# A change to a kernel

A Trainium2 kernel in raw Bass. Each change is traced through the code before it is run; then its result is given, and at the end why.

## The inputs

From the reference program:

~~~python
D_MODEL = 1024
BATCH = 1
SEQ = 512
DEPTH = 1
D_CONV = D_MODEL // 2
CONV_WIDTH = 31
M_INNER = D_MODEL // 2
M_HEADS = 4
M_HEAD_DIM = M_INNER // M_HEADS
QK_CONV_WIDTH = 4
CHUNK = 64
N_GROUPS = 4
E_PER_GROUP = 8
N_EXPERTS = N_GROUPS * E_PER_GROUP
TOP_K = 2
D_EXPERT = D_MODEL // 2
EXPERT_ROWS = 128
RMS_EPS = 1e-6
LN_EPS = 1e-5
IN_WIDTHS = (D_CONV, D_CONV, M_INNER, M_INNER, M_INNER, M_INNER, M_HEADS, M_HEADS, D_MODEL, D_MODEL)
D_IN = 2 * D_CONV + 4 * M_INNER + 2 * M_HEADS + 2 * D_MODEL
DEPTH_2 = 2
N_A_LAYERS = DEPTH_2 // 2
N_B_LAYERS = DEPTH_2 - N_A_LAYERS
A_HEADS = 8
A_DK = 128
A_DV = 128
A_CONV = 4
A_CHUNK = 64
A_QK = A_HEADS * A_DK
A_V = A_HEADS * A_DV
A_IN = 2 * A_QK + 2 * A_V + 2 * A_HEADS
B_HEADS = 16
B_KV_HEADS = 4
B_GROUP = B_HEADS // B_KV_HEADS
B_DH = 64
B_WINDOW = 128
B_BLOCK = 128
FFN_DIM = 2816
FFN_CONV = 3
EPS = 1e-6
_drawn_inputs = setup_inputs
def setup_inputs(seed=0):
    out = dict(first_inputs(seed))
    for name, value in second_inputs(seed + 1).items():
        if name != "x":
            out[name + "_2"] = value
    return out
def setup_inputs(seed=0):
    import zlib
    import numpy as np
    out = dict(_drawn_inputs(seed))
    spreads = {}
    factors = {'g_norm1': 6.671,
     'conv_dw_b': 5.256,
     'conv_ln_g': 8.0,
     'conv_ln_b': 6.669,
     'qk_conv_b': 7.338,
     'm_norm_g': 8.0,
     'g_norm2': 3.239,
     'b_rg': 8.0,
     'b_re': 8.0,
     'kv_norm_2': 3.631,
     'kv_b_2': 3.668,
     'b_norm_2': 6.147,
     'b_b_q_2': 8.0,
     'b_b_o_2': 9.834,
     'f_conv_b_2': 2.992,
     'b_sinks_2': 7.7}
    for name, (base, spread) in spreads.items():
        noise = np.random.default_rng([zlib.crc32(name.encode()), seed]).standard_normal(out[name].shape)
        drawn = base * np.exp(spread * noise) if base else spread * noise
        out[name] = __import__('jax').numpy.asarray(drawn.astype(out[name].dtype))
    for name, factor in factors.items():
        out[name] = (out[name] * factor).astype(out[name].dtype)
    return out
~~~

## The kernel

This version passes the check below. Parts that the changes do not touch are left out, as marked.

~~~python
from contextlib import ExitStack
import numpy as np
import concourse.bass as bass
from concourse import mybir
ALU = mybir.AluOpType
ACT = mybir.ActivationFunctionType
AX = mybir.AxisListType.X
F32 = mybir.dt.float32
F32R = mybir.dt.float32r
I32 = mybir.dt.int32
P = 128
D = 1024
T = 512
KD = D // P
NT = T // P
NEG = -1.0e30
DC = 512
CT = DC // P
TAPS = 31
QTAPS = 4
MH = 4
E = 32
NG = 4
EPG = 8
NB = 2 * T // P + E
DH = 8
LEVELS = 7
AH = 16
HD = 64
KVH = 4
FF = 2816
FT = FF // P
FU = 11
VECS = [("c", 8), ("b_ada", 48), ("g_norm1", 8), ("conv_dw_w", TAPS * 4), ("conv_dw_b", 4), ("conv_ln_g", 4),
# ... lines 35 to 37 left out
VOFF, NVEC = {}, 0
# ... lines 39 to 41 left out
ROWS = [("b_router", NG + E), ("a_gate", 2 * DH), ("kv_b_v", 256), ("sinks", AH)]
ROFF, NROW = {}, 0
# ... lines 44 to 46 left out
CONSTS = [("ident", P), ("ones", P), ("after", P), ("tri_strict", P), ("tri_incl", P),
          ("iota4", NG), ("iota8", EPG), ("iotab", NB)]
COFF, NCST = {}, 0
# ... lines 50 to 56 left out
UNITS = UNITS1 + UNITS2
NU1, NU = len(UNITS1), len(UNITS)
UIDX = {n: i for i, n in enumerate(UNITS)}
GROUPS = ([([f"in{i}"], "A") for i in range(10)] + [(["conv_out"], "D")] * 2 + [(["m_out"], "D")] * 2
# ... lines 61 to 66 left out
TILE_DONE, UNIT_USED, EMPTIED = [], {}, []
# ... lines 68 to 79 left out
def tile_done(u, j):
    if UNITS[u] == "kv" and j == 2:
        j = 3
    return UNIT_USED[UNITS[NU1 - 1]] + 4 * (u - NU1) + j + 1
def split_count(u, j):
    return 4 * (u - NU1) + j + 1
def build(nc, xt_in, wada, wall, wexp, w_if, w_router, w_ab, vecs, rows, b_if, cst_in, ints, att_bias, levels_in, out_t):
    f_tok = nc.dram_tensor("h2_tokens", [T, D], F32, kind="Internal").ap()
    y_asg = nc.dram_tensor("y_assignments", [2 * T, D], F32, kind="Internal").ap()
    slots = nc.dram_tensor("slot_table", [(NB + 2) * P, 2], I32, kind="Internal").ap()
    ctx = ExitStack()
    with ctx:
        def sb(name, shape, dt=F32):
            return ctx.enter_context(nc.sbuf_tensor(name, shape, dt))
        sems = {}
        def S(name):
            if name not in sems:
                sems[name] = ctx.enter_context(nc.semaphore(name))
            return sems[name]
        PS = ctx.enter_context(nc.psum_tensor("PS", [P, 8, 512], F32))
        with ExitStack() as views:
            def view(name, *dims):
                return views.enter_context(nc.sbuf_tensor(name, [P, *dims], F32R))
# ... lines 103 to 111 left out
        A = sb("A", [P, 59, 512])
# ... lines 113 to 118 left out
        eps = sb("eps", [P, 4])
# ... lines 120 to 122 left out
        def V(name, i=0, n=1):
            return vec[:, VOFF[name] + i:VOFF[name] + i + n]
        def C(name):
            w = dict(CONSTS)[name]
            return cst[:, COFF[name]:COFF[name] + w]
        def R(name):
            w = dict(ROWS)[name]
            return row[:, ROFF[name]:ROFF[name] + w]
        ident, ones = C("ident"), C("ones")
# ... lines 132 to 142 left out
        def carve(*dims):
            n = int(np.prod(dims))
            v = A[:, 48:59, :].rearrange("p a b -> p (a b)")[:, used_r[0]:used_r[0] + n]
            used_r[0] += n
            if len(dims) == 2:
                return v.rearrange("p (a b) -> p a b", b=dims[1])
            if len(dims) == 3:
                return v.rearrange("p (a b c) -> p a b c", b=dims[1], c=dims[2])
            return v
        lg = carve(NT, NG + E)
        rs = [carve(NT) for _ in range(14)]
# ... lines 154 to 163 left out
        ab = sb("ab", [P, NT, 2 * DH])
        dl = [sb(f"dl{i}", [P, NT, DH]) for i in range(6)]
        glast = sb("glast", [P, DH])
        sm = [sb(f"sm{i}", [P, 2, 8]) for i in range(4)]
        moe_w = [[ring[:, 0], ring[:, 1], A[:, 0:8]], [A[:, 8:16], A[:, 16:24], A[:, 24:32]]]
        xg = [A[:, 32 + 2 * j:34 + 2 * j, :] for j in range(2)]
        xgT = [A[:, 36 + 2 * j:38 + 2 * j, :] for j in range(2)]
        hid = [A[:, 40 + j, :] for j in range(2)]
        hidT = [A[:, 42 + j, :] for j in range(2)]
        yb = [A[:, 44 + 2 * j:46 + 2 * j, :] for j in range(2)]
        PAIRS_MIN = 2 * T // T * (T // P) // 2
        PAIRS_MAX = NB // 2
        def rwait(eng, sem, value):
            eng.wait_ge(sem, value)
            eng.sem_inc(S("waits"), 1)
        def pairs(eng):
            eng.wait_ge(S("blocks"), 1)
            return eng.value_load(blki[0:1, NB:NB + 1], min_val=PAIRS_MIN, max_val=PAIRS_MAX)
        block = ctx.enter_context(nc.Block())
        def freed(eng, g):
            if g >= 0:
                e, n = EMPTIED[g]
                eng.wait_ge(S({"A": "ev_act", "D": "ev_dve", "X": "xt"}[e]), n)
        def hidden_hi(t):
            if t < 13:
                return top_r[:, t, :]
            return h_r[:, t - 13, :] if t < 21 else h_hi_r[:, 0, :]
        def ada_sums(a):
            return A[:, 52 + a if a < 4 else 12 + a, :]
        def unit_slot(name):
            return UIDX[name] % 2
        def unit_here(eng, name):
            u = UIDX[name]
            eng.wait_ge(S(f"unit{u % 2}"), 16 * (u // 2 + 1))
        @block.sync
        def _(sp):
# ... lines 200 to 209 left out
            def load_ada(a):
                if a >= 2:
                    sp.wait_ge(S("ada_used"), a - 1)
                sp.dma_start(A[:, 24 + 8 * (a % 2):32 + 8 * (a % 2), :], wada[a]).then_inc(S(f"ada{a % 2}"), 16)
# ... lines 214 to 227 left out
            sp.wait_ge(S("f_tok"), 16 * NT)
            def expert(b, j, part):
                e = sp.value_load(blki[0:1, bass.ds(b, 1)], min_val=0, max_val=E - 1)
                return wexp[bass.ds(e, 1), part].rearrange("a p k n -> p (a k) n")
            order = [(0, 0), (0, 1), (1, 0), (1, 1), (0, 2), (1, 2)]
            for j, part in order:
                if j == 1 and part < 2:
                    sp.wait_ge(S(f"w0{part}"), 16)
                sp.dma_start(moe_w[j][part], expert(j, j, part)).then_inc(S(f"w{j}{part}"), 16)
            with sp.Fori(1, n) as i:
                for j, part in order:
                    rwait(sp, S("m_dn" if part == 2 else "m_gu"), 2 * i + j - 1)
                    sp.dma_start(moe_w[j][part], expert(2 * i + j, j, part)).then_inc(S(f"w{j}{part}"), 16)
            for j in range(2):
                rwait(sp, S(f"sc{j}"), 16 * n + 16 * NT)
            rwait(sp, S("m_dn"), 2 * n)
            for t in range(NT):
                sp.dma_start(A[:, 4 * t:4 * t + 4, :], y_asg.rearrange("(t p c) d -> t p (c d)", p=P, c=2)[t]).then_inc(S("y2"), 16)
            for u in range(NU1, NU1 + 2):
                sp.dma_start(ring[:, u % 2], wall[u]).then_inc(S(f"unit{u % 2}"), 16)
            sp.dma_start(wab[:], w_ab).then_inc(S("small3"), 16)
            sp.dma_start(levels[:], levels_in.rearrange("p (l f) -> p l f", f=P)).then_inc(S("small3"), 16)
            def load(u):
                sp.wait_ge(S("mm"), UNIT_USED[UNITS[u - 2]])
                sp.dma_start(ring[:, u % 2], wall[u]).then_inc(S(f"unit{u % 2}"), 16)
            def load_up(layer):
                u0 = UIDX[f"up{layer}_0"]
                load(u0)
                load(u0 + 1)
                with sp.Fori(0, (FU - 3) // 2) as i:
                    for j in range(2):
                        sp.wait_ge(S("mm"), 8 * i + UNIT_USED[UNITS[u0 + j]])
                        sp.dma_start(ring[:, (u0 + j) % 2], wall[bass.ds(2 * i + u0 + 2 + j, 1)].rearrange("a p k n -> p (a k) n")).then_inc(S(f"unit{(u0 + j) % 2}"), 16)
                load(u0 + FU - 1)
# ... lines 262 to 266 left out
            sp.wait_ge(S("xt"), 40)
            sp.dma_start(A[:, 12:20, :], att_bias.rearrange("p a b -> p (a b)").rearrange("p (a b) -> p a b", b=512)).then_inc(S("bias"), 16)
            for u in range(UIDX["w_q1"] + 1, UIDX["up1_0"]):
                load(u)
# ... lines 271 to 277 left out
        def _(pe):
# ... lines 279 to 294 left out
            def wait_h(n):
                pe.wait_ge(S("h"), KD * (n + 1))
            def norm(n, bank):
                for k in range(KD):
                    pe.wait_ge(S("sq"), KD * n + k + 1)
                    mm(PS[:, bank, :], ones, sq[:, k % 2, :], start=k == 0, stop=k == KD - 1).then_inc(S("sq_used"), 1)
            pe.wait_ge(S("small"), 80)
            norm(0, 0)
            def ada(a, bank):
                pe.wait_ge(S("ada_used"), a + 1)
                for j in range(4):
                    last = mm(PS[:, bank, 4 * a + j:4 * a + j + 1], ada_sums(a)[:, j * P:(j + 1) * P], ones[:, 0:1], start=True, stop=True)
                last.then_inc(S("ada_sum"), 1)
# ... lines 308 to 360 left out
            pe.wait_ge(S("ya_in"), CT)
            pe.wait_ge(S("ml_std"), MH)
            for m in range(2):
                group(G_CONV + m, CT, lambda k: A[:, 40 + k, :], k0=0 if m == 0 else 4)
            pe.wait_ge(S("hm"), MH)
            for m in range(2):
                group(G_MOUT + m, CT, lambda k: A[:, 8 + k, :], k0=0 if m == 0 else 4)
# ... lines 368 to 386 left out
                    mm(PS[:, 6, t * E:(t + 1) * E], C("tri_strict") if u == t else ones, asg[2][:, u, :], start=u == 0, stop=u == t)
            for u in range(NT):
                last = mm(PS[:, 7, 0:E], ones, asg[2][:, u, :], start=u == 0, stop=u == NT - 1)
            last.then_inc(S("rank"), 1)
            n = pairs(pe)
            pe.wait_ge(S("ht_ev"), NT)
            with pe.Fori(0, n) as i:
                for j in range(2):
                    pe.wait_ge(S(f"xg{j}"), 16 * i + 16)
                    for k in range(KD):
                        last = nc.tensor.transpose(PS[:, k // 4, (k % 4) * P:(k % 4 + 1) * P], xg[j][:, k // 4, (k % 4) * P:(k % 4 + 1) * P], ident)
                    last.then_inc(S("m_tr"), 1)
                    pe.wait_ge(S("m_xT"), 2 * i + j + 1)
                    for part in range(2):
                        pe.wait_ge(S(f"w{j}{part}"), 16 * i + 16)
                        for k in range(KD):
                            last = mm(PS[:, 2 + 2 * j + part, :], xgT[j][:, k // 4, (k % 4) * P:(k % 4 + 1) * P], moe_w[j][part][:, k, :],
                                      start=k == 0, stop=k == KD - 1)
                    last.then_inc(S("m_gu"), 1)
                for j in range(2):
                    pe.wait_ge(S("m_h"), 2 * i + j + 1)
                    for k in range(4):
                        last = nc.tensor.transpose(PS[:, 0, k * P:(k + 1) * P], hid[j][:, k * P:(k + 1) * P], ident)
                    last.then_inc(S("m_ht"), 1)
                    pe.wait_ge(S("m_hT"), 2 * i + j + 1)
                    pe.wait_ge(S(f"w{j}2"), 16 * i + 16)
                    pe.wait_ge(S("m_y"), 2 * i + j + 1)
                    for m in range(2):
                        for k in range(4):
                            last = mm(PS[:, 6 + m, :], hidT[j][:, k * P:(k + 1) * P], moe_w[j][2][:, 4 * m + k, :], start=k == 0, stop=k == 3)
                    last.then_inc(S("m_dn"), 1)
            for t in range(NT):
                pe.wait_ge(S("y_sum"), t + 1)
            for k in range(KD):
                for t in range(NT):
                    last = nc.tensor.transpose(PS[:, k, t * P:(t + 1) * P], A[:, 16 + 2 * t + k // 4, (k % 4) * P:(k % 4 + 1) * P], ident)
                last.then_inc(S("yT"), 1)
            norm(2, 0)
            def product(out, w, x_, first, last_):
                mm(out, w[0], x_[0], start=first, stop=False)
                mm(out, w[0], x_[1], start=False, stop=False)
                return mm(out, w[1], x_[0], start=False, stop=last_)
            def w_split(slot, k, cols):
                return w_hi_r[:, k, cols], ring_r[:, slot, k, cols]
            def h_split(k):
                return h_hi_r[:, k, :], h_r[:, k, :]
            def hb_split(k):
                return hb_hi_r[:, k, :], top_r[:, k, :]
            def wait_split(n):
                pe.wait_ge(S("h_lo"), KD * n)
            def sgroup(g, rhs):
                name = GROUPS[g][0][0]
                freed(pe, g - 2)
                for j in range(4):
                    pe.wait_ge(S("w_lo"), split_count(UIDX[name], j))
                    for k in range(KD):
                        last = product(PS[:, 4 * (g % 2) + j, :], w_split(unit_slot(name), k, slice(j * P, (j + 1) * P)), rhs(k), k == 0, k == KD - 1)
                    last.then_inc(S("mm"), 1)
# ... lines 445 to 486 left out
            def heads(bank, lhs, rhs, sets=(0, 1)):
                for hd in range(4 * sets[0], 4 * sets[-1] + 4):
                    last = mm(PS[:, bank + hd // 4, (hd % 4) * P:(hd % 4 + 1) * P], lhs(hd), rhs(hd), start=True, stop=True)
                return last
            def hv(u):
                return lambda hd: A[:, u + hd // 4, (hd % 4) * P:(hd % 4 + 1) * P]
            def identity(hd):
                return ident
            for c in range(NT):
                cols = slice(c * P, (c + 1) * P)
                def qT(hd):
                    return A[:, hd, cols]
                def kT(hd):
                    return A[:, 8 + hd, cols]
# ... lines 501 to 595 left out
            def scores(n):
                b, m = n // 2, n % 2
                if n >= 2:
                    pe.wait_ge(S("at_o"), n - 1)
                k0 = max(b - 1, 0) * P
                for hh in range(8):
                    base = 64 * (hh // 4)
                    last = mm(PS[:, 4 * m + hh // 2, (hh % 2) * 256 + (0 if b else P):(hh % 2) * 256 + 256],
                              A[base:base + HD, 4 * m + hh % 4, b * P:(b + 1) * P], A[base:base + HD, 8 + m, k0:(b + 1) * P], start=True, stop=True)
                last.then_inc(S("at_s"), 1)
# ... lines 606 to 636 left out
        def _(act):
            a_ = nc.scalar.activation
            chain = [0]
            def link(ins):
                chain[0] += 1
                ins.then_inc(S("act"), 1)
                act.wait_ge(S("act"), chain[0])
            def inv_sqrt(dst, src, e, scale):
                link(a_(dst, src, ACT.Ln, bias=eps[:, e:e + 1], scale=scale))
                return a_(dst, dst, ACT.Exp, scale=-0.5)
            def norm(n):
                for k in range(KD):
                    if n == 0:
                        act.wait_ge(S("x_in"), 16)
                    else:
                        act.wait_ge(S("xt"), KD * (n - 1) + k + 1)
                    if KD * n + k >= 2:
                        act.wait_ge(S("sq_used"), KD * n + k - 1)
                    a_(sq[:, k % 2, :], x[:, k, :], ACT.Square).then_inc(S("sq"), 1)
                act.wait_ge(S("sq_used"), KD * (n + 1))
                bank = NORM_BANK[n]
                inv_sqrt(rstd[:], PS[:, bank, :], 0, 1.0 / D).then_inc(S("std"), 1)
# ... lines 659 to 678 left out
            for m in range(8):
                act.wait_ge(S("qk_cv"), m + 1)
                a_(A[:, 44 + m, :], A[:, 44 + m, :], ACT.Silu).then_inc(S("qk"), 1)
            for i in range(CT):
                act.wait_ge(S("cl_d"), i + 1)
# ... lines 684 to 686 left out
            for i in range(CT):
                act.wait_ge(S("cl_n"), i + 1)
                a_(A[:, 40 + i, :], A[:, 40 + i, :], ACT.Silu, bias=V("conv_ln_b", i)).then_inc(S("ya_in"), 1)
            act.wait_ge(S("gT_ev"), 1)
            for hd in range(MH):
# ... lines 692 to 694 left out
                for s in range(NT):
# ... lines 696 to 698 left out
                    if s < NT - 1:
                        a_(A[:, 52 + s, (s + 1) * P:T], A[:, 0, (s + 1) * P:T], ACT.Exp, bias=bias).then_inc(S("ml_w"), 1)
                act.wait_ge(S("ml_n"), hd + 1)
                a_(A[:, 2, :], PS[:, 7, :], ACT.Abs).then_inc(S("ml_ad"), 1)
            for hd in range(MH):
                act.wait_ge(S("ml_d"), hd + 1)
                a_(A[:, 12 + hd, :], A[:, 8 + hd, :], ACT.Square).then_inc(S("ml_sq"), 1)
            for hd in range(MH):
                act.wait_ge(S("ml_var"), hd + 1)
                a_(A[:, 4 + hd, :], PS[:, 4 + hd, :], ACT.Ln, bias=eps[:, 1:2], scale=1.0 / P).then_inc(S("ml_ln"), 1)
            act.wait_ge(S("ml_ln"), MH)
            for hd in range(MH):
                a_(A[:, 4 + hd, :], A[:, 4 + hd, :], ACT.Exp, scale=-0.5).then_inc(S("ml_std"), 1)
            norm(1)
            for k in range(KD):
                act.wait_ge(S("h_pre"), KD + k + 1)
                a_(h[:, k, :], h[:, k, :], ACT.Identity, bias=mod[:, 24 + k:25 + k]).then_inc(S("h"), 1)
            for t in range(NT):
                act.wait_ge(S("ht_mm"), t + 1)
                a_(A[:, 2 * t:2 * t + 2, :], PS[:, 2 + 2 * (t % 2):4 + 2 * (t % 2), :], ACT.Copy).then_inc(S("ht_ev"), 1)
            act.wait_ge(S("rg"), 1)
            a_(r4[0], r4[0], ACT.Exp).then_inc(S("rexp"), 1)
            act.wait_ge(S("rg"), 2)
            a_(rs[8], rs[8], ACT.Exp).then_inc(S("rexp"), 1)
            n = pairs(act)
            with act.Fori(0, n) as i:
                for j in range(2):
                    act.wait_ge(S("m_tr"), 2 * i + j + 1)
                    a_(xgT[j], PS[:, 0:2, :], ACT.Copy).then_inc(S("m_xT"), 1)
                    act.wait_ge(S("m_gu"), 2 * i + j + 1)
                    a_(hid[j], PS[:, 2 + 2 * j, :], ACT.Silu).then_inc(S("m_sg"), 1)
                for j in range(2):
                    act.wait_ge(S("m_dn"), 2 * i + j + 1)
                    rwait(act, S(f"sc{j}"), 16 * i + 16 * NT)
                    a_(yb[j], PS[:, 6:8, :], ACT.Copy).then_inc(S("m_y"), 1)
            norm(2)
            def w_hi(u, j, load_count=None, free_count=None, slot=None):
                slot = u % 2 if slot is None else slot
                act.wait_ge(S(f"unit{slot}"), 16 * (u // 2 + 1) if load_count is None else load_count)
                if free_count is not None or u > NU1:
                    act.wait_ge(S("mm"), tile_done(u - 1, j) if free_count is None else free_count)
                a_(w_hi_r[:, :, j * P:(j + 1) * P], ring[:, slot, :, j * P:(j + 1) * P], ACT.Copy).then_inc(S("w_hi"), 1)
            def h_hi(ready, count, src=None, dst=None):
                for k in range(KD):
                    act.wait_ge(S(ready), count - KD + k + 1)
                    a_((h_hi_r if dst is None else dst)[:, k, :], h[:, k, :] if src is None else A[:, src + k, :], ACT.Copy).then_inc(S("h_hi"), 1)
            norm(3)
            for j in range(4):
                w_hi(NU1, j)
            h_hi("h", KD * 3)
            act.wait_ge(S("ab_ev"), 1)
            a_(dl[0][:], ab[:, :, 0:DH], ACT.Sigmoid).then_inc(S("ab_a"), 1)
            link(a_(dl[1][:], ab[:, :, DH:2 * DH], ACT.Abs))
            link(a_(dl[1][:], dl[1][:], ACT.Exp, scale=-1.0))
            a_(dl[1][:], dl[1][:], ACT.Ln, bias=eps[:, 2:3]).then_inc(S("ab_a"), 1)
            a_(glast[:], R("a_gate")[:, DH:2 * DH], ACT.Exp).then_inc(S("ab_a"), 1)
            for m in range(24):
                w_hi(NU1 + 1 + m // 4, m % 4)
                act.wait_ge(S("ev_dve"), EMPTIED[G_AIN][1] - 4 + m + 1)
                u = A[:, m if m < 16 else 30 + m, :]
                a_(u, u, ACT.Silu).then_inc(S("a_silu"), 1)
            for g in (6, 7):
                for j in range(4):
                    if g == 6:
                        w_hi(NU1 + 7, j)
                    act.wait_ge(S("mm"), TILE_DONE[G_AIN + g][j])
                    a_(A[:, 16 + 4 * (g - 6) + j, :], PS[:, 4 * ((G_AIN + g) % 2) + j, :], ACT.Silu).then_inc(S("ev_act"), 1)
            act.wait_ge(S("a_silu"), 24)
            for half in range(2):
# ... lines 768 to 777 left out
            for t in range(NT):
                act.wait_ge(S("vk_mm"), 2 * t + 2)
                b = 4 * (t % 2) + 2
                a_(A[:, 32 + 2 * t:34 + 2 * t, :], PS[:, b:b + 2, :], ACT.Copy).then_inc(S("kt"), 1)
            act.wait_ge(S("gc"), 1)
            a_(dl[3][:], dl[2][:], ACT.Exp).then_inc(S("eg"), 1)
            for c in range(NT):
                act.wait_ge(S("d_mm"), 3 * c + 1)
# ... lines 786 to 788 left out
                for l in range(1, LEVELS):
                    for s in range(2):
                        act.wait_ge(S(f"d_p{s}"), LEVELS * c + l + 1)
                        a_(A[:, 54 + s, :], PS[:, s, :], ACT.Copy).then_inc(S(f"d_p1{s}"), 1)
                for s in range(2):
                    act.wait_ge(S("d_vn"), 2 * c + s + 1)
                    a_(A[:, 40 + s, :], PS[:, 2 + s, :], ACT.Copy).then_inc(S("d_vs"), 1)
                for s in range(2):
                    act.wait_ge(S("d_om"), 2 * c + s + 1)
                    a_(h[:, 4 * s:4 * s + 4, c * P:(c + 1) * P], PS[:, 4 + s, :].rearrange("p (a b) -> p a b", b=P), ACT.Copy).then_inc(S("d_o"), 1)
            act.wait_ge(S("d_o"), 2 * NT)
            act.wait_ge(S("d_S"), 2 * NT)
# ... lines 801 to 803 left out
            for hd in range(DH):
                if hd >= 2:
                    act.wait_ge(S("o_mm"), hd - 1)
                a_(sq[:, hd % 2, :], h[:, hd, :], ACT.Square).then_inc(S("o_sq"), 1)
            for hd in range(DH):
                act.wait_ge(S("o_mm"), hd + 1)
                a_(A[:, 46 + hd, :], PS[:, hd, :], ACT.Ln, bias=eps[:, 0:1], scale=1.0 / P).then_inc(S("o_ln"), 1)
            act.wait_ge(S("o_ln"), DH)
            for hd in range(DH):
                a_(A[:, 46 + hd, :], A[:, 46 + hd, :], ACT.Exp, scale=-0.5).then_inc(S("o_r"), 1)
            h_hi("o", DH)
            for m in range(2):
                for j in range(4):
                    w_hi(u + m + 1, j)
            def ffn(layer, g_up):
                ev0 = EMPTIED[g_up][1] - 4
                u0 = UIDX[f"up{layer}_0"]
                def unit(u, par, i):
                    for j in range(4):
                        w_hi(u0 + par + 1, j, 16 * i + 16 * ((u0 + par + 1) // 2 + 1), 8 * i + tile_done(u0 + par, j))
                        if j < 2:
                            act.wait_ge(S("ev_dve"), 4 * u + ev0 + j + 1)
                            t = A[:, 22 + 4 * par + j, :]
                            a_(t, t, ACT.Silu).then_inc(S("f_act"), 1)
                def hidden(tiles):
                    for t in tiles:
                        act.wait_ge(S("f_hid"), FT * layer + t + 1)
                        a_(hidden_hi(t), A[:, t, :], ACT.Copy).then_inc(S("f_hi"), 1)
                with act.Fori(0, FU // 2) as i:
                    for j in range(2):
# ... lines 834 to 851 left out
            def exps(n):
                b, m = n // 2, n % 2
                act.wait_ge(S("at_m"), 2 * n + 2)
                link(a_(sm[2][:, m, :], sm[2][:, m, :], ACT.Exp))
                for hh in range(8):
                    p = A[:, 20 + 4 * m + hh // 2, (hh % 2) * 256 + (0 if b else P):(hh % 2) * 256 + 256]
                    last = a_(p, p, ACT.Exp, bias=sm[0][:, m, hh:hh + 1], accum_out=sm[1][:, m, hh:hh + 1])
                last.then_inc(S("at_p"), 1)
# ... lines 860 to 885 left out
        def _(dve):
            chain = [0]
            ts, tt, stt, cp = nc.vector.tensor_scalar, nc.vector.tensor_tensor, nc.vector.scalar_tensor_tensor, nc.vector.tensor_copy
            def link(ins):
                chain[0] += 1
                ins.then_inc(S("dve"), 1)
                dve.wait_ge(S("dve"), chain[0])
# ... lines 893 to 896 left out
            def ada_acc(a):
                dve.wait_ge(S(f"ada{a % 2}"), 16 * (a // 2 + 1))
                w = A[:, 24 + 8 * (a % 2):32 + 8 * (a % 2), :]
                acc = ada_sums(a)
                link(ts(acc, w[:, 0, :], silc[:, 0:1], None, ALU.mult))
                for k in range(1, KD):
                    ins = stt(acc, w[:, k, :], silc[:, k:k + 1], acc, ALU.mult, ALU.add)
                    if k < KD - 1:
                        link(ins)
                ins.then_inc(S("ada_used"), 1)
            def mod_ev(n, bank):
                dve.wait_ge(S("ada_sum"), 4 * n + 4)
                tt(mod[:, 16 * n:16 * n + 16], PS[:, bank, 16 * n:16 * n + 16], V("b_ada", 16 * n, 16), ALU.add).then_inc(S("mod_ev"), 1)
            def gain(layer, gname, sc):
                link(ts(gm[:, layer, :], mod[:, sc:sc + KD], 1.0, None, ALU.add))
                link(tt(gm[:, layer, :], gm[:, layer, :], V(gname, 0, KD), ALU.mult))
            def norm(n, g, dst, done):
                dve.wait_ge(S("std"), n + 1)
                for k in range(KD):
                    stt(dst[:, k, :], x[:, k, :], g[:, k:k + 1], rstd[:], ALU.mult, ALU.mult).then_inc(S(done), 1)
# ... lines 917 to 943 left out
            def conv(dst, src, taps, w, b):
                if b is None:
                    link(ts(dst, src, w(taps - 1), None, ALU.mult))
                else:
                    link(ts(dst, src, w(taps - 1), b, ALU.mult, ALU.add))
                for j in range(taps - 2, -1, -1):
                    s = taps - 1 - j
                    ins = stt(dst[:, s:T], src[:, 0:T - s], w(j), dst[:, s:T], ALU.mult, ALU.add)
                    if j:
                        link(ins)
                return ins
            def conv_u(i):
                conv(A[:, 40 + i, :], A[:, i, :], TAPS, lambda j: V("conv_dw_w", CT * j + i), V("conv_dw_b", i)).then_inc(S("cv"), 1)
            def conv_qk(m):
                dve.wait_ge(S("ev_act"), 8 + m + 1)
                conv(A[:, 44 + m, :], A[:, 8 + m, :], QTAPS, lambda j: V("qk_conv_w", 8 * j + m), V("qk_conv_b", m)).then_inc(S("qk_cv"), 1)
# ... lines 960 to 1025 left out
            def b3(v, w):
                return v.rearrange("p (a b) -> p a b", b=1).broadcast_to([P, NT, w])
            def bnum(name, w):
                return C(name).rearrange("p (a b) -> p a b", a=1).broadcast_to([P, NT, w])
            def first_of(dst, vals, mx, num, w, t1):
                link(nc.vector.tensor_reduce(mx, vals, AX, ALU.max))
                link(tt(t1, vals, b3(mx, w), ALU.is_lt))
                link(stt(t1, t1, 1000.0, bnum(num, w), ALU.mult, ALU.add))
                link(nc.vector.tensor_reduce(rs[13], t1, AX, ALU.min))
                link(tt(dst, bnum(num, w), b3(rs[13], w), ALU.is_equal))
# ... lines 1036 to 1075 left out
            for c in range(2):
                link(tt(asg[4], asg[3], asg[c], ALU.mult))
                link(nc.vector.tensor_reduce(rs[9 + c], asg[4], AX, ALU.add))
                cp(posi[:, c, :], rs[9 + c]).then_inc(S("posi"), 1)
            pend = er[4][0:1, :].rearrange("p (a b) -> p a b", a=1).broadcast_to([1, NB, E])
            link(tt(blk[0:1], pend, C("iotab")[0:1, :].rearrange("p (a b) -> p a b", b=1).broadcast_to([1, NB, E]), ALU.is_le))
            link(nc.vector.tensor_reduce(blkf[0:1, 0:NB], blk[0:1], AX, ALU.add))
            link(ts(blkf[0:1, 0:NB], blkf[0:1, 0:NB], float(E - 1), None, ALU.min))
            link(ts(blkf[0:1, NB:NB + 1], er[4][0:1, E - 1:E], 0.5, 0.25, ALU.mult, ALU.add))
            link(cp(blki[0:1, 0:NB], blkf[0:1, 0:NB]))
            cp(blki[0:1, NB:NB + 1], blkf[0:1, NB:NB + 1]).then_inc(S("blocks"), 1)
            nc.vector.memset(rs[12], 0.0).then_inc(S("m_y"), 1)
            n = pairs(dve)
            with dve.Fori(0, n) as i:
                for j in range(2):
                    dve.wait_ge(S("m_sg"), 2 * i + j + 1)
                    tt(hid[j], hid[j], PS[:, 3 + 2 * j, :], ALU.mult).then_inc(S("m_h"), 1)
                for j in range(2):
                    dve.wait_ge(S("m_ht"), 2 * i + j + 1)
                    cp(hidT[j], PS[:, 0, :]).then_inc(S("m_hT"), 1)
            dve.wait_ge(S("y2"), 16 * NT)
            for t in range(NT):
                y2 = A[:, 4 * t:4 * t + 4, :].rearrange("p a b -> p (a b)")
                yy = A[:, 16 + 2 * t:18 + 2 * t, :].rearrange("p a b -> p (a b)")
                link(ts(yy, y2[:, D:2 * D], wtok[:, 1, t:t + 1], None, ALU.mult))
                stt(yy, y2[:, 0:D], wtok[:, 0, t:t + 1], yy, ALU.mult, ALU.add).then_inc(S("y_sum"), 1)
# ... lines 1102 to 1104 left out
            norm(2, V("g_final", 0, KD), x, "xt")
            def w_lo(u, j, count=None, slot=None):
                slot = u % 2 if slot is None else slot
                dve.wait_ge(S("w_hi"), split_count(u, j) if count is None else count)
                cols = slice(j * P, (j + 1) * P)
                tt(ring_r[:, slot, :, cols], ring[:, slot, :, cols], w_hi_r[:, :, cols].bitcast(F32), ALU.subtract).then_inc(S("w_lo"), 1)
            h_sets = [0]
            def h_lo(src=None):
                for k in range(KD):
                    dve.wait_ge(S("h_hi"), KD * h_sets[0] + k + 1)
                    v, r, top = (h[:, k, :], h_r[:, k, :], h_hi_r[:, k, :]) if src is None else (A[:, src + k, :], top_r[:, k, :], hb_hi_r[:, k, :])
                    tt(r, v, top.bitcast(F32), ALU.subtract).then_inc(S("h_lo"), 1)
                h_sets[0] += 1
            norm(3, V("a_norm", 0, KD), h, "h")
# ... lines 1119 to 1147 left out
            def per_head(v, n=DH):
                return v.rearrange("p (a b) -> p a b", b=1).broadcast_to([P, n, P])
            def h3(v):
                return v.rearrange("p a (b c) -> p (a b) c", c=P)
            def m4(v):
                return v.rearrange("p (a b) -> p a b", b=P)
# ... lines 1154 to 1179 left out
                def nl(l, s):
                    tt(m4(A[:, 48 + s, :]), m4(A[:, 46 + s, :]), levels[:, l:l + 1, :].broadcast_to([P, 4, P]), ALU.mult).then_inc(S(f"d_nl{s}"), 1)
# ... lines 1182 to 1223 left out
            def ffn(layer, g_up, g_dn):
                ev0 = EMPTIED[g_up][1] - 4
                mm0 = TILE_DONE[g_up][0]
                LINKS = 8
# ... lines 1228 to 1230 left out
                    def flink(ins):
                        done[0] += 1
                        ins.then_inc(S("dve_f"), 1)
                        dve.wait_ge(S("dve_f"), LINKS * u + (LINKS * FU * layer + done[0]))
# ... lines 1235 to 1240 left out
                        def col(name, base):
                            return vec[:, bass.ds(2 * u + (VOFF[name] + base + tile), 1)]
# ... lines 1243 to 1251 left out
                def hidden(tiles):
                    for t in tiles:
                        dve.wait_ge(S("f_hi"), FT * layer + t + 1)
                        tt(hid_r[:, t, :], A[:, t, :], hidden_hi(t).bitcast(F32), ALU.subtract).then_inc(S("f_lo"), 1)
# ... lines 1256 to 1292 left out
            def ph(m, b):
                v = A[:, 20 + 4 * m:24 + 4 * m, :].rearrange("p a (b c) -> p (a b) c", c=256)
                return v if b else v[:, :, P:256]
# ... lines 1296 to 1333 left out
        def _(pool):
            pool.wait_ge(S("slots0"), 16)
            pool.wait_ge(S("small2"), 48)
            pool.wait_ge(S("posi"), 2)
            for t in range(NT):
                for c in range(2):
                    pool.indirect_dma_start(slots, bass.IndirectOffsetOnAxis(ap=posi[:, c, t:t + 1], axis=0),
                                            tok[:, 2 * t + c, :], None).then_inc(S(f"sc{c}"), 16)
            n = pairs(pool)
            for c in range(2):
                pool.wait_ge(S(f"sc{c}"), 16 * NT)
            pool.wait_ge(S("f_tok"), 16 * NT)
            def gather(b, j):
                pool.dma_start(idx[:, j, :], slots[bass.ds(b * P, P), :]).then_inc(S(f"idx{j}"), 16)
            def gather2(j, count):
                rwait(pool, S(f"idx{j}"), count)
                pool.indirect_dma_start(xg[j].rearrange("p a b -> p (a b)"), None, f_tok,
                                        bass.IndirectOffsetOnAxis(ap=idx[:, j, 0:1], axis=0)).then_inc(S(f"xg{j}"), 16)
            for j in range(2):
                gather(j, j)
            for j in range(2):
                gather2(j, 16)
            with pool.Fori(0, n) as i:
                for j in range(2):
                    rwait(pool, S(f"sc{j}"), 16 * i + 16 * NT)
                    rwait(pool, S(f"idx{j}"), 16 * i + 16)
                    nc.gpsimd.tensor_copy(sidx[:, j, :], idx[:, j, :]).then_inc(S("sidx"), 1)
                    rwait(pool, S("sidx"), 2 * i + j + 1)
                    rwait(pool, S(f"xg{j}"), 16 * i + 16)
                    gather(2 * i + 2 + j, j)
                    rwait(pool, S("m_tr"), 2 * i + j + 1)
                    gather2(j, 16 * i + 32)
                for j in range(2):
                    rwait(pool, S("m_y"), 2 * i + j + 2)
                    pool.indirect_dma_start(y_asg, bass.IndirectOffsetOnAxis(ap=sidx[:, j, 1:2], axis=0),
                                            yb[j].rearrange("p a b -> p (a b)"), None, bounds_check=2 * T - 1,
                                            oob_is_err=False).then_inc(S(f"sc{j}"), 16)
            for j in range(2):
                rwait(pool, S(f"xg{j}"), 16 * n + 16)
                rwait(pool, S(f"idx{j}"), 16 * n + 16)
NORM_BANK = [0, 0, 0, 0, 0, 4, 0, 4]
def slab(w, k0, nk, c0, nc_=512):
    return w[k0 * P:(k0 + nk) * P, c0:c0 + nc_].reshape(nk, P, nc_).transpose(1, 0, 2)
def feat(v):
    return np.ascontiguousarray(v.reshape(-1, P).T)
def pack(I):
# ... lines 1380 to 1382 left out
    def put(name, *slabs):
        o = 0
        for s in slabs:
            wall[UIDX[name], :, o:o + s.shape[1]] = s
            o += s.shape[1]
# ... lines 1388 to 1438 left out
    none = np.tile(np.array([0, 2 * T], np.int64), (P, NB + 2))
# ... lines 1440 to 1448 left out
def kernel(**inputs):
    import concourse.bacc as bacc
    from concourse.bass_utils import run_bass_kernel_spmd
    arrays = {name: np.ascontiguousarray(v) for name, v in pack(inputs).items()}
    nc = bacc.Bacc("TRN2", target_bir_lowering=False, num_devices=1)
    handles = {name: nc.dram_tensor(name, list(v.shape), mybir.dt.from_np(v.dtype), kind="ExternalInput").ap() for name, v in arrays.items()}
    out_t = nc.dram_tensor("out_t", [P, KD, T], F32, kind="ExternalOutput").ap()
    build(nc, out_t=out_t, **handles)
    result = run_bass_kernel_spmd(nc, [arrays], core_ids=[0])
    return np.ascontiguousarray(result.results[0]["out_t"].transpose(1, 0, 2).reshape(D, T).T[None])
~~~

## The check

Each version is built for the chip and then run in the instruction-level simulator with its race detector on. The run must end, and the outputs must be finite and agree with the reference within bounds. A version can fail by a data race, a semaphore race, a deadlock, NaN or inf, wrong values, a read of memory that it has not written, or a refusal by the build. The simulator fills memory that was never written with NaN and refuses most reads of bytes that still belong to an earlier tile. The race detector takes semaphore waits and drains, with what follows from them, as order. Queue order serves between TensorE's matmuls and transposes, except in the row-tile case below; on another engine it does not order a compute instruction's write after an earlier compute instruction's read, whatever the distance. It also counts as data races, when nothing orders them, two engines on one PSUM bank and 32-partition quadrant, reads included; two matmuls from different row tiles of one tiling mode into one bank and quadrant; and two Pool instructions in which different Q7 cores both read or both write the same 16 partitions, the cores being counted from each operand's start partition. A wait on an engine's compute instruction covers its earlier compute instructions. Most reads of SBUF or PSUM bytes last written under another tensor's name are refused, padding included.

## Change 1, to the kernel above

~~~diff
--- before.py
+++ after.py
@@ -167,12 +167,28 @@
         sm = [sb(f"sm{i}", [P, 2, 8]) for i in range(4)]
         moe_w = [[ring[:, 0], ring[:, 1], A[:, 0:8]], [A[:, 8:16], A[:, 16:24], A[:, 24:32]]]
         xg = [A[:, 32 + 2 * j:34 + 2 * j, :] for j in range(2)]
-        xgT = [A[:, 36 + 2 * j:38 + 2 * j, :] for j in range(2)]
         hid = [A[:, 40 + j, :] for j in range(2)]
-        hidT = [A[:, 42 + j, :] for j in range(2)]
         yb = [A[:, 44 + 2 * j:46 + 2 * j, :] for j in range(2)]
         PAIRS_MIN = 2 * T // T * (T // P) // 2
         PAIRS_MAX = NB // 2
+        def a_r(u, n=1):
+            for first, size, v in ((0, FT, hid_r), (22, 8, hb_hi_r), (30, 8, w_hi_r), (38, 8, h_hi_r), (46, 13, top_r)):
+                if first <= u and u + n <= first + size:
+                    return v[:, u - first:u - first + n, :]
+        xT_hi, xT_lo = [[a_r(u + 2 * j, 2) for j in range(2)] for u in (48, 36)]
+        hT_hi, hT_lo = [[a_r(u + j)[:, 0, :] for j in range(2)] for u in (52, 42)]
+        PIECES, DEPTH = 24, 4
+        def piece(p):
+            return (p // 8, p % 8 // 4, 2 * (p % 4)) if p < 16 else ((p - 16) // 4, 2, 2 * (p % 4))
+        def m_weights(p):
+            j, part, k = piece(p)
+            w = 8 * (3 * j + part - 2)
+            lo = ring_r[:, part, k:k + 2, :] if w < 0 else a_r(w + k, 2)
+            return moe_w[j][part][:, k:k + 2, :], lo, h_r[:, 2 * (p % DEPTH):2 * (p % DEPTH) + 2, :]
+        def m_turn(i, n):
+            return 4 * i + (n + 1)
+        def m_used(i, p, back=0):
+            return PIECES * i + (DEPTH + p + 1 - PIECES * back)
         def rwait(eng, sem, value):
             eng.wait_ge(sem, value)
             eng.sem_inc(S("waits"), 1)
@@ -236,11 +252,11 @@
                 sp.dma_start(moe_w[j][part], expert(j, j, part)).then_inc(S(f"w{j}{part}"), 16)
             with sp.Fori(1, n) as i:
                 for j, part in order:
-                    rwait(sp, S("m_dn" if part == 2 else "m_gu"), 2 * i + j - 1)
+                    rwait(sp, S("m_pc"), m_used(i, 19 + 4 * j if part == 2 else 8 * j + 4 * part + 3, back=1))
                     sp.dma_start(moe_w[j][part], expert(2 * i + j, j, part)).then_inc(S(f"w{j}{part}"), 16)
             for j in range(2):
                 rwait(sp, S(f"sc{j}"), 16 * n + 16 * NT)
-            rwait(sp, S("m_dn"), 2 * n)
+            rwait(sp, S("m_pc"), m_used(n, PIECES - 1, back=1))
             for t in range(NT):
                 sp.dma_start(A[:, 4 * t:4 * t + 4, :], y_asg.rearrange("(t p c) d -> t p (c d)", p=P, c=2)[t]).then_inc(S("y2"), 16)
             for u in range(NU1, NU1 + 2):
@@ -390,31 +406,52 @@
             last.then_inc(S("rank"), 1)
             n = pairs(pe)
             pe.wait_ge(S("ht_ev"), NT)
+            def rows_T(j, count):
+                pe.wait_ge(S(f"xg{j}"), count)
+                for k in range(KD):
+                    last = nc.tensor.transpose(PS[:, k // 4, (k % 4) * P:(k % 4 + 1) * P], xg[j][:, k // 4, (k % 4) * P:(k % 4 + 1) * P], ident)
+                last.then_inc(S("m_tr"), 1)
+            def hidden_T(j, i):
+                pe.wait_ge(S("m_h"), 2 * i + j + 1)
+                for k in range(4):
+                    last = nc.tensor.transpose(PS[:, 0, k * P:(k + 1) * P], hid[j][:, k * P:(k + 1) * P], ident)
+                last.then_inc(S("m_tr"), 1)
+            rows_T(0, 16)
             with pe.Fori(0, n) as i:
-                for j in range(2):
-                    pe.wait_ge(S(f"xg{j}"), 16 * i + 16)
-                    for k in range(KD):
-                        last = nc.tensor.transpose(PS[:, k // 4, (k % 4) * P:(k % 4 + 1) * P], xg[j][:, k // 4, (k % 4) * P:(k % 4 + 1) * P], ident)
-                    last.then_inc(S("m_tr"), 1)
-                    pe.wait_ge(S("m_xT"), 2 * i + j + 1)
-                    for part in range(2):
-                        pe.wait_ge(S(f"w{j}{part}"), 16 * i + 16)
-                        for k in range(KD):
-                            last = mm(PS[:, 2 + 2 * j + part, :], xgT[j][:, k // 4, (k % 4) * P:(k % 4 + 1) * P], moe_w[j][part][:, k, :],
-                                      start=k == 0, stop=k == KD - 1)
-                    last.then_inc(S("m_gu"), 1)
-                for j in range(2):
-                    pe.wait_ge(S("m_h"), 2 * i + j + 1)
-                    for k in range(4):
-                        last = nc.tensor.transpose(PS[:, 0, k * P:(k + 1) * P], hid[j][:, k * P:(k + 1) * P], ident)
-                    last.then_inc(S("m_ht"), 1)
-                    pe.wait_ge(S("m_hT"), 2 * i + j + 1)
-                    pe.wait_ge(S(f"w{j}2"), 16 * i + 16)
-                    pe.wait_ge(S("m_y"), 2 * i + j + 1)
-                    for m in range(2):
-                        for k in range(4):
-                            last = mm(PS[:, 6 + m, :], hidT[j][:, k * P:(k + 1) * P], moe_w[j][2][:, 4 * m + k, :], start=k == 0, stop=k == 3)
-                    last.then_inc(S("m_dn"), 1)
+                for p in range(PIECES):
+                    j, part, k0 = piece(p)
+                    if p in (0, 8):
+                        pe.wait_ge(S("m_xl"), m_turn(i, j))
+                    if p == 8:
+                        pe.wait_ge(S("m_y1"), i + 1)
+                    if p in (16, 20):
+                        pe.wait_ge(S("m_xl"), m_turn(i, 2 + j))
+                    if p == 16:
+                        pe.wait_ge(S("m_y0"), i + 1)
+                    pe.wait_ge(S("m_lo"), PIECES * i + p + 1)
+                    _, lo, hi = m_weights(p)
+                    for q in range(2):
+                        k = k0 + q
+                        if part < 2:
+                            out, cols = PS[:, 2 + 2 * j + part, :], slice((k % 4) * P, (k % 4 + 1) * P)
+                            x_hi, x_lo = xT_hi[j][:, k // 4, cols], xT_lo[j][:, k // 4, cols]
+                            first, final = k == 0, k == KD - 1
+                        else:
+                            out, cols = PS[:, (6 if j == 0 else 4) + k // 4, :], slice((k % 4) * P, (k % 4 + 1) * P)
+                            x_hi, x_lo = hT_hi[j][:, cols], hT_lo[j][:, cols]
+                            first, final = k % 4 == 0, k % 4 == 3
+                        mm(out, x_hi, hi[:, q, :], start=first, stop=False)
+                        mm(out, x_lo, hi[:, q, :], start=False, stop=False)
+                        last = mm(out, x_hi, lo[:, q, :], start=False, stop=final)
+                    last.then_inc(S("m_pc"), 1)
+                    if p == 3:
+                        rows_T(1, 16 * i + 16)
+                    if p == 12:
+                        hidden_T(0, i)
+                    if p == 17:
+                        hidden_T(1, i)
+                    if p == 21:
+                        rows_T(0, 16 * i + 32)
             for t in range(NT):
                 pe.wait_ge(S("y_sum"), t + 1)
             for k in range(KD):
@@ -705,8 +742,8 @@
                 a_(A[:, 12 + hd, :], A[:, 8 + hd, :], ACT.Square).then_inc(S("ml_sq"), 1)
             for hd in range(MH):
                 act.wait_ge(S("ml_var"), hd + 1)
-                a_(A[:, 4 + hd, :], PS[:, 4 + hd, :], ACT.Ln, bias=eps[:, 1:2], scale=1.0 / P).then_inc(S("ml_ln"), 1)
-            act.wait_ge(S("ml_ln"), MH)
+                last = a_(A[:, 4 + hd, :], PS[:, 4 + hd, :], ACT.Ln, bias=eps[:, 1:2], scale=1.0 / P)
+            link(last)
             for hd in range(MH):
                 a_(A[:, 4 + hd, :], A[:, 4 + hd, :], ACT.Exp, scale=-0.5).then_inc(S("ml_std"), 1)
             norm(1)
@@ -721,16 +758,44 @@
             act.wait_ge(S("rg"), 2)
             a_(rs[8], rs[8], ACT.Exp).then_inc(S("rexp"), 1)
             n = pairs(act)
+            def rows_hi(j, count):
+                act.wait_ge(S("m_tr"), count)
+                a_(xT_hi[j], PS[:, 0:2, :], ACT.Copy).then_inc(S("m_xh"), 1)
+            def hidden_hi_T(j, i):
+                act.wait_ge(S("m_tr"), m_turn(i, 2 + j))
+                a_(hT_hi[j], PS[:, 0, :], ACT.Copy).then_inc(S("m_xh"), 1)
+            def y_out(j, used, scattered):
+                act.wait_ge(S("m_pc"), used)
+                rwait(act, S(f"sc{j}"), scattered)
+                a_(yb[j], PS[:, 6 - 2 * j:8 - 2 * j, :], ACT.Copy).then_inc(S(f"m_y{j}"), 1)
+            def silu_gate(j, i):
+                act.wait_ge(S("m_pc"), m_used(i, 8 * j + 3))
+                a_(hid[j], PS[:, 2 + 2 * j, :], ACT.Silu).then_inc(S("m_sg"), 1)
+            rows_hi(0, 1)
             with act.Fori(0, n) as i:
-                for j in range(2):
-                    act.wait_ge(S("m_tr"), 2 * i + j + 1)
-                    a_(xgT[j], PS[:, 0:2, :], ACT.Copy).then_inc(S("m_xT"), 1)
-                    act.wait_ge(S("m_gu"), 2 * i + j + 1)
-                    a_(hid[j], PS[:, 2 + 2 * j, :], ACT.Silu).then_inc(S("m_sg"), 1)
-                for j in range(2):
-                    act.wait_ge(S("m_dn"), 2 * i + j + 1)
-                    rwait(act, S(f"sc{j}"), 16 * i + 16 * NT)
-                    a_(yb[j], PS[:, 6:8, :], ACT.Copy).then_inc(S("m_y"), 1)
+                for p in range(PIECES):
+                    j, part, k = piece(p)
+                    if k == 0:
+                        act.wait_ge(S(f"w{j}{part}"), 16 * i + 16)
+                    act.wait_ge(S("m_pc"), m_used(i, p - DEPTH))
+                    w, _, hi = m_weights(p)
+                    a_(hi, w, ACT.Copy).then_inc(S("m_hi"), 1)
+                    if p == 3:
+                        y_out(1, m_used(i, PIECES - 1, back=1), 16 * i + 16 * (NT - 1))
+                    if p == 7:
+                        rows_hi(1, m_turn(i, 1))
+                        silu_gate(0, i)
+                    if p == 15:
+                        silu_gate(1, i)
+                    if p == 16:
+                        hidden_hi_T(0, i)
+                    if p == 21:
+                        hidden_hi_T(1, i)
+                y_out(0, m_used(i, 19), 16 * i + 16 * NT)
+                rows_hi(0, m_turn(i, 4))
+            rwait(act, S("m_pc"), m_used(n, PIECES - 1, back=1))
+            rwait(act, S("sc1"), 16 * n + 16 * (NT - 1))
+            a_(yb[1], PS[:, 4:6, :], ACT.Copy).then_inc(S("m_y1"), 1)
             norm(2)
             def w_hi(u, j, load_count=None, free_count=None, slot=None):
                 slot = u % 2 if slot is None else slot
@@ -807,8 +872,8 @@
                 a_(sq[:, hd % 2, :], h[:, hd, :], ACT.Square).then_inc(S("o_sq"), 1)
             for hd in range(DH):
                 act.wait_ge(S("o_mm"), hd + 1)
-                a_(A[:, 46 + hd, :], PS[:, hd, :], ACT.Ln, bias=eps[:, 0:1], scale=1.0 / P).then_inc(S("o_ln"), 1)
-            act.wait_ge(S("o_ln"), DH)
+                last = a_(A[:, 46 + hd, :], PS[:, hd, :], ACT.Ln, bias=eps[:, 0:1], scale=1.0 / P)
+            link(last)
             for hd in range(DH):
                 a_(A[:, 46 + hd, :], A[:, 46 + hd, :], ACT.Exp, scale=-0.5).then_inc(S("o_r"), 1)
             h_hi("o", DH)
@@ -1084,15 +1149,36 @@
             link(ts(blkf[0:1, NB:NB + 1], er[4][0:1, E - 1:E], 0.5, 0.25, ALU.mult, ALU.add))
             link(cp(blki[0:1, 0:NB], blkf[0:1, 0:NB]))
             cp(blki[0:1, NB:NB + 1], blkf[0:1, NB:NB + 1]).then_inc(S("blocks"), 1)
-            nc.vector.memset(rs[12], 0.0).then_inc(S("m_y"), 1)
+            nc.vector.memset(rs[12], 0.0).then_inc(S("m_y0"), 1)
+            nc.vector.memset(rs[11], 0.0).then_inc(S("m_pc"), DEPTH)
             n = pairs(dve)
+            def rows_lo(j, count):
+                dve.wait_ge(S("m_xh"), count)
+                tt(xT_lo[j], PS[:, 0:2, :], xT_hi[j].bitcast(F32), ALU.subtract).then_inc(S("m_xl"), 1)
+            def hidden_lo_T(j, i):
+                dve.wait_ge(S("m_xh"), m_turn(i, 2 + j))
+                tt(hT_lo[j], PS[:, 0, :], hT_hi[j].bitcast(F32), ALU.subtract).then_inc(S("m_xl"), 1)
+            def hidden_rows(j, i):
+                dve.wait_ge(S("m_sg"), 2 * i + j + 1)
+                dve.wait_ge(S("m_pc"), m_used(i, 8 * j + 7))
+                tt(hid[j], hid[j], PS[:, 3 + 2 * j, :], ALU.mult).then_inc(S("m_h"), 1)
+            rows_lo(0, 1)
             with dve.Fori(0, n) as i:
-                for j in range(2):
-                    dve.wait_ge(S("m_sg"), 2 * i + j + 1)
-                    tt(hid[j], hid[j], PS[:, 3 + 2 * j, :], ALU.mult).then_inc(S("m_h"), 1)
-                for j in range(2):
-                    dve.wait_ge(S("m_ht"), 2 * i + j + 1)
-                    cp(hidT[j], PS[:, 0, :]).then_inc(S("m_hT"), 1)
+                for p in range(PIECES):
+                    dve.wait_ge(S("m_hi"), PIECES * i + p + 1)
+                    w, lo, hi = m_weights(p)
+                    tt(lo, w, hi.bitcast(F32), ALU.subtract).then_inc(S("m_lo"), 1)
+                    if p == 7:
+                        rows_lo(1, m_turn(i, 1))
+                    if p == 10:
+                        hidden_rows(0, i)
+                    if p == 16:
+                        hidden_lo_T(0, i)
+                    if p == 18:
+                        hidden_rows(1, i)
+                    if p == 21:
+                        hidden_lo_T(1, i)
+                rows_lo(0, m_turn(i, 4))
             dve.wait_ge(S("y2"), 16 * NT)
             for t in range(NT):
                 y2 = A[:, 4 * t:4 * t + 4, :].rearrange("p a b -> p (a b)")
@@ -1361,10 +1447,10 @@
                     rwait(pool, S("sidx"), 2 * i + j + 1)
                     rwait(pool, S(f"xg{j}"), 16 * i + 16)
                     gather(2 * i + 2 + j, j)
-                    rwait(pool, S("m_tr"), 2 * i + j + 1)
+                    rwait(pool, S("m_tr"), m_turn(i, j))
                     gather2(j, 16 * i + 32)
                 for j in range(2):
-                    rwait(pool, S("m_y"), 2 * i + j + 2)
+                    rwait(pool, S(f"m_y{j}"), i + 2)
                     pool.indirect_dma_start(y_asg, bass.IndirectOffsetOnAxis(ap=sidx[:, j, 1:2], axis=0),
                                             yb[j].rearrange("p a b -> p (a b)"), None, bounds_check=2 * T - 1,
                                             oob_is_err=False).then_inc(S(f"sc{j}"), 16)
~~~

### Trace

1. The diff, hunk by hunk.
 - Buffers: `xgT` and `hidT` go. New are `xT_hi` (A units 48-51), `xT_lo` (36-39), `hT_hi` (52, 53), `hT_lo` (42, 43), four hi slots in `h_r`, and lo pieces in place over the weights.
 - SP: weight reloads and the final wait move to `m_pc`.
 - PE: 24 pieces of two k-slabs each, three products per slab. `rows_T` and `hidden_T` are placed between pieces. Banks 0-1 hold transposes, 2-5 gate and up, 6-7 and 4-5 down.
 - ACT: two norm waits become `link(last)`. The loop makes hi pieces, hi rows, silu and `yb`.
 - DVE: `m_y0` and `m_pc` are seeded by memsets of `rs[12]` and `rs[11]`. The loop makes lo pieces, lo rows and gated rows.
 - Pool: waits become `m_turn(i, j)` and `m_y{j}`.

2. View ranges. `a_r` covers 0-21, 22-29, 30-37, 38-45 and 46-58. The lo base is `8 * (3 * j + part - 2)`: -16 and -8 go to the ring, then 0, 8, 16, 24. For base 16, k=4 gives 20-21 (`hid_r`) and k=6 gives 22-23 (`hb_hi_r`). For base 24, k=4 ends at 29. `xT_lo` at 36 ends at 37 and at 38 begins the next view. No request returns None. Each lo piece lands on its own weights, read once as `A` or `ring` by ACT and by DVE first; the next DMA rewrites the bytes under that name. This closes.

3. `m_pc` counts. The seed is 4. Piece p of trip i brings it to 24i + 4 + p + 1. ACT waits `m_used(i, p - DEPTH)`: trip 0, p=0 gives 1; p=4 gives 5, which is PE piece 0; trip 1, p=0 gives 25, which is piece 20 of trip 0. SP at trip 1 for (0,0) waits 24+4+4-24 = 8, piece 3 of trip 0, and for (1,2) waits 28, piece 23. The counts are exact. PE's first increment needs `m_lo`, issued by DVE after both memsets, so the two producers are ordered.

4. Can the interleaving deadlock? `m_tr` runs 1, then 4i+2 (after p3), 4i+3 (after p12), 4i+4 (after p17), 4i+5 (after p21).
 - ACT after p7 needs 4i+2, given after PE p3, and silu needs PE p3. ACT p8 needs PE p4.
 - DVE after p10 needs PE p7. PE after p12 needs that `m_h`.
 - ACT p16 needs PE p12, then `m_tr` 4i+3. DVE after p16 gives `m_xl` 4i+3 to PE p16.
 - DVE after p18 needs PE p15. PE after p17 needs it; DVE's hi 18 needs only PE p14.
 - ACT p21 needs PE p17. DVE after p21 gives `m_xl` 4i+4 to PE p20.
 Nothing is circular.

5. Pool and `yb`. In trip 0 the second scatter waits `m_y1 >= 2`, supplied at ACT trip 1, p=3. The last trip waits n+1, supplied by the copy after ACT's loop. ACT trip 1, p=3 needs rows 0 of trip 1, gathered earlier in Pool trip 0 before that wait, so it can run. `sc1 >= 16*i + 48` at trip 0 is below 64, but `m_tr >= 1` follows `xg0`, which follows Pool's wait for all 64. At trip i, the next scatter cannot be issued before this copy. The partial-increment suspicion closes. The last trip gathers blocks 2n and 2n + 1, inside the table of NB + 2 blocks.

6. PSUM. Bank 0: `hidden_T(0)` follows `m_xl` 4i+2 at p8; `hidden_T(1)` follows 4i+3 at p16; `rows_T(0)` follows 4i+4 at p20. DVE reads after ACT through `m_xh`. Banks 4-5: down products at p20 follow `hidden_T(1)`, hence `m_h` 2i+2, after silu and the multiply. The next trip's p8 waits `m_y1 >= i + 1`. Banks 6-7 wait `m_y0`. The trip 0 `y_out(1)` reads banks 4-5 filled by the earlier token transposes. The Trainium skill makes two engines on one bank and quadrant an error even for reads; every pair here has a wait.

7. Hi slots in `h_r`: ACT piece p+4 waits PE piece p, which followed DVE's lo piece p. The older `h` contents were read by PE before `ht_ev` and the routing. This closes.

8. The new units 48-53. Who else holds them? `carve` returns slices of `A[:, 48:59, :]` at `used_r[0]`. The first carve is `lg` (4 x 36 = 144 words), then fourteen `rs` of 4 words. The initial value of `used_r` is in a left-out line. If it is 0, the ordinary start of such a bump allocator, `rs[11]` is words 188-191 and `rs[12]` words 192-195, all in unit 48, hence under `xT_hi[0]` (units 48-49).

9. Are the router's accesses to that scratch finished before `rows_hi(0, 1)`? DVE's routing precedes the `blocks` increment, and PE's reads of `asg[2]` precede its `m_tr`. Those close. The seeds do not: `nc.vector.memset(rs[12], 0.0).then_inc(S("m_y0"), 1)` and `nc.vector.memset(rs[11], 0.0).then_inc(S("m_pc"), DEPTH)` come after the `blocks` increment, so a wait on `blocks` does not cover them.

10. Does another path order ACT's first write after those memsets? ACT runs `n = pairs(act)` (blocks), then `rows_hi(0, 1)`, which waits `m_tr >= 1`. PE's `rows_T(0, 16)` waits `xg0 >= 16`, having waited `blocks`, `ht_ev` and the rank inputs. Pool's `gather2(0, 16)` waits `posi`, `blocks`, `sc`, `idx0` and `f_tok`. None waits `m_y0` or `m_pc`. ACT's first wait on `m_pc` stands inside the loop, after `a_(xT_hi[0], PS[:, 0:2, :], ACT.Copy)`. PE's first `m_y0` wait is at p16. So two writes to the same words, DVE's and ACT's, are unordered. In the old code nothing but the scratch lay in those units during the loop, so the same seed there was harmless.

11. In time the memsets probably finish long before the gather, so values would likely be right, but between DVE and ACT the check takes only waits and drains, with what follows from them, as order. Whether `wtok`, read after the loop, also lies under units 48-53 cannot be told, since its allocation is left out.

12. The norm links: `link(last)` waits on the last Ln, which covers the earlier ones on that engine, so the Exp passes are ordered. Printed lines show no other reader of `ml_ln` or `o_ln`. The increment of 4 on a memset is unusual for a compute instruction. The Trainium skill gives 1 for compute semaphores; no printed line shows a refusal.

13. Weighing: piece counts, banks and turns hold. The fault met first is the unordered overlap of the two seed memsets with `xT_hi[0]`, before the first trip. It depends on `used_r` starting at or near 0, which is likely. The forecast is a data race in SBUF.

Verdict before the run: it fails with a data race (chance of passing: 27 in 100).

### Result

The version failed with a data race.

~~~text
RaceCondition: Single-core race (core 0)
WRITE(top_r) without proper synchronization with prior op WRITE(A) which is DVE instruction #449, but this WRITE is only synchronized with DVE instructions through #448.
Prior Instruction I-9755 : DVE Memset out=[dt.float32@A_set+24768:[[30208, 128], [1, 4]]] mode=Const constant=0  update:S[m_y0]++1
Current Instruction I-7378 : ACT Activation wait:S[m_tr]>=1 out=[dt.float32r@top_r_set+1024:[[6656, 128], [1, 1024]]] in=[dt.float32@PS_set:[[4096, 128], [1, 1024]], 0, 1, 0] func=ActivationFunctionType.Copy  update:S[m_xh]++1
~~~

## Trying a fix

Steps 8 to 10 found it. I-9755, DVE #449, clears `rs[12]` at 24768 = 48 * 512 + 192; I-7378 writes 1024 words from unit 48, knowing DVE only through #448, the `blocks` copy. Both seeds, `rs[11]` too, must precede that increment.

~~~diff
--- before.py
+++ after.py
@@ -1149,7 +1149,7 @@
             link(ts(blkf[0:1, NB:NB + 1], er[4][0:1, E - 1:E], 0.5, 0.25, ALU.mult, ALU.add))
             link(cp(blki[0:1, 0:NB], blkf[0:1, 0:NB]))
-            cp(blki[0:1, NB:NB + 1], blkf[0:1, NB:NB + 1]).then_inc(S("blocks"), 1)
             nc.vector.memset(rs[12], 0.0).then_inc(S("m_y0"), 1)
             nc.vector.memset(rs[11], 0.0).then_inc(S("m_pc"), DEPTH)
+            cp(blki[0:1, NB:NB + 1], blkf[0:1, NB:NB + 1]).then_inc(S("blocks"), 1)
             n = pairs(dve)
             def rows_lo(j, count):
~~~

The `blocks` increment now follows both memsets, and `pairs(act)` waits on it before `rows_hi(0, 1)`. The linked copy before the seeds still covers earlier users of the scratch on DVE. No count or space changes. The remaining risk is a hidden fault: `wtok` or other left-out scratch under units 48-53, or `sc1 >= 48` standing against four scatters. A pass is more likely than not. Chance of passing: 72 in 100.

The patched version passed the check.

The pass confirms that both seeds can stand before the `blocks` increment and that neither doubt of the forecast, `wtok` or `sc1`, shows a fault in this check; the patched version was not run on a chip. The patch cures the fault and gives up nothing of the change: `blocks` only follows two more small memsets. The moves were not tested one at a time. With their operands under `xT_hi[0]`, both seeds need an order before ACT's copy, but the `blocks` increment, which the try says they must precede, is only one way to give it. An untested alternative is an ACT wait for `m_pc` at `DEPTH` before `rows_hi(0, 1)`.

## Why change 1 failed

The deciding rule, from the check, is that waits and drains, with what follows from them, give order, and a wait on an engine's compute instruction covers its earlier compute instructions but not its later ones. Before the change `xgT` lay in units 36 to 39, so the seed after `blocks` shared no bytes with ACT's copy.

On a chip a late memset would zero row data. The Trainium skill calls unsynchronised access a real hazard. The gather delay makes harm improbable; not run.

The trace in hindsight. The forecast was right, by the true cause; steps 8 to 10 decided it: the scratch address, the seeds after `blocks`, and ACT's first copy. Step 8 rested on a left-out line, "If it is 0"; the address in the message confirms it. The pass settles the other doubts for this check: step 11's `wtok` gave no fault in the patched version, which keeps the unit layout, and step 12's increment of 4 was built, as the patched version keeps `DEPTH` = 4. The second overlapping seed, `rs[11]`, still shares words with `xT_hi[0]` there, but now comes before `blocks`.

To carry over. When a change gives an arena's units to a new buffer, check every surviving dummy write used only to seed a semaphore: where its operand lies, and whether it comes after the increment that the new writer waits on.
